# A change to a kernel

A Trainium2 kernel in Tile. Each change is traced through the code before it is run; then its result is given, and at the end why.

## The inputs

From the reference program:

~~~python
D_MODEL = 1024
BATCH = 1
SEQ = 512
DEPTH = 2
DEC_BATCH = 1
DEC_SEQ = 32
PAST_LEN = 256
CHUNK = 64
N_LEFT_CHUNKS = 8
N_BAND = N_LEFT_CHUNKS + 1
BAND_ROWS = N_LEFT_CHUNKS * CHUNK
HEAD_DIM = 64
N_HEADS_A = 8
W_A = N_HEADS_A * HEAD_DIM
REL_CLIP = 128
N_HEADS_B = 8
W_B = N_HEADS_B * HEAD_DIM
W_C = 512
N_BLOCKS_C = 8
BLOCK_C = W_C // N_BLOCKS_C
CONV_W = 4
LRU_C = 8.0
PLE_DIM = 256
N_BRANCH = 3
ROPE_BASE = 10000.0
ALPHA = (2 * DEPTH) ** 0.25
BETA = (8 * DEPTH) ** -0.25
LN_EPS = 1e-5
NEG_INF = -1e30
SPLITS = [W_A] * 4 + [W_B] * 4 + [W_C] * 2 + [D_MODEL] * 3
N_IN = sum(SPLITS)
kernel_name = 'hybrid_chunk_stream_encoder_step'
_drawn_inputs = setup_inputs
def setup_inputs(seed: int = 0) -> dict:
    key = jax.random.key(seed)
    ks = iter(jax.random.split(key, 32))
    def nrm(shape, scale):
        return jax.random.normal(next(ks), shape, jnp.float32) * scale
    rows = min(BAND_ROWS, PAST_LEN)
    a0 = jax.random.uniform(next(ks), (DEPTH, W_C), jnp.float32, 0.9, 0.999)
    sig = a0 ** (1.0 / LRU_C)
    return {
        'x_prompt': nrm((BATCH, SEQ, D_MODEL), 1.0),
        'x_sample': nrm((DEC_BATCH, DEC_SEQ, D_MODEL), 1.0),
        'p_prompt': nrm((DEPTH, BATCH, SEQ, PLE_DIM), 1.0),
        'p_sample': nrm((DEPTH, DEC_BATCH, DEC_SEQ, PLE_DIM), 1.0),
        'cache_k_a': nrm((DEPTH, DEC_BATCH, rows, N_HEADS_A, HEAD_DIM), 1.0),
        'cache_v_a': nrm((DEPTH, DEC_BATCH, rows, N_HEADS_A, HEAD_DIM), 1.0),
        'state_ret': nrm((DEPTH, DEC_BATCH, N_HEADS_B, HEAD_DIM, HEAD_DIM), 0.5),
        'state_conv': nrm((DEPTH, DEC_BATCH, CONV_W - 1, W_C), 1.0),
        'state_lru': nrm((DEPTH, DEC_BATCH, W_C), 0.5),
        'w_in': nrm((DEPTH, D_MODEL, N_IN), D_MODEL ** -0.5),
        'rel_table': nrm((DEPTH, N_HEADS_A, 2 * REL_CLIP + 1), 0.5),
        'gn_gain': 1.0 + nrm((DEPTH, W_B), 0.1),
        'conv_w': nrm((DEPTH, CONV_W, W_C), CONV_W ** -0.5),
        'conv_b': nrm((DEPTH, W_C), 0.02),
        'w_gate_a': nrm((DEPTH, N_BLOCKS_C, BLOCK_C, BLOCK_C), BLOCK_C ** -0.5),
        'b_gate_a': nrm((DEPTH, W_C), 0.02),
        'w_gate_x': nrm((DEPTH, N_BLOCKS_C, BLOCK_C, BLOCK_C), BLOCK_C ** -0.5),
        'b_gate_x': nrm((DEPTH, W_C), 0.02),
        'lru_lambda': jnp.log(sig) - jnp.log1p(-sig),
        'w_branch': nrm((DEPTH, N_BRANCH, W_A, D_MODEL), (W_A ** -0.5) * BETA),
        'w_out': nrm((DEPTH, D_MODEL, D_MODEL), (D_MODEL ** -0.5) * BETA),
        'ln_gain': 1.0 + nrm((DEPTH, D_MODEL), 0.05),
        'ln_bias': nrm((DEPTH, D_MODEL), 0.02),
        'w_ple': nrm((DEPTH, PLE_DIM, D_MODEL), PLE_DIM ** -0.5),
        'w_ple_gate': nrm((DEPTH, D_MODEL, D_MODEL), D_MODEL ** -0.5),
    }
def setup_inputs(seed=0):
    import zlib
    import numpy as np
    out = dict(_drawn_inputs(seed))
    spreads = {}
    factors = {'cache_k_a': 8.0,
     'cache_v_a': 7.447,
     'rel_table': 8.0,
     'gn_gain': 7.822,
     'b_gate_a': 8.0,
     'b_gate_x': 7.785}
    for name, (base, spread) in spreads.items():
        noise = np.random.default_rng([zlib.crc32(name.encode()), seed]).standard_normal(out[name].shape)
        drawn = base * np.exp(spread * noise) if base else spread * noise
        out[name] = jnp.asarray(drawn.astype(out[name].dtype))
    for name, factor in factors.items():
        out[name] = (out[name] * factor).astype(out[name].dtype)
    return out
~~~

## The kernel

This version passes the check below. Parts that the changes do not touch are left out, as marked.

~~~python
from contextlib import ExitStack
import numpy as np
import concourse.bass as bass
import concourse.tile as tile
from concourse import mybir
from concourse._compat import with_exitstack
F32 = mybir.dt.float32
F32R = mybir.dt.float32r
AF = mybir.ActivationFunctionType
ALU = mybir.AluOpType
MUL, ADD, SUB = ALU.mult, ALU.add, ALU.subtract
L = 2
D = 1024
NP, NS = 512, 32
N = NP + NS
H2 = N // 2
PAST = 256
HB = 64
ALPHA = float((2 * L) ** 0.25)
EPS = 1e-5
NEG = -1e30
BRANCH = {"A": 0, "B": 1, "C": 2}
# ... lines 23 to 37 left out
def blocks_of(kind):
    return 2 if kind == "pl" else 4 if kind[0] == "b" else 8
UNITS = layer_units()
BLOCKS = [(kind, t, k) for g in UNITS for k in range(blocks_of(g[0][0])) for kind, t in g]
NB = len(BLOCKS)
NCH = NB // 8
LEAD = 8
STEP = 6
IDLE = [0]
C_ID, C_O64, C_O1K, C_MK = 0, 128, 256, 384
C_COS, C_SIN = 512, 512 + N
C_XQ = C_SIN + N
C_XK = C_XQ + 4 * 128
C_G128, C_G32 = C_XK + 4 * 128, C_XK + 4 * 128 + 4
NC_ = C_G32 + 4
P_CW, P_CB, P_BA, P_BX, P_LAM, P_GN, P_LG, P_LB = 0, 16, 20, 24, 28, 32, 36, 44
P_SC, P_SL = 52, 64
P_WG, P_S0 = 68, 68 + 512
NPAR = P_S0 + 256
def constants():
# ... lines 58 to 65 left out
    c[:, C_COS:C_COS + N] = np.tile(np.cos(ang), (4, 1))
# ... lines 67 to 77 left out
    return c
def bc(ap, dims):
    return bass.AP(ap.tensor, ap.offset, [ap.ap[0], *dims])
@with_exitstack
def encoder(ctx: ExitStack, tc, xT, pT, W, RB, KC, VC, PAR, CST, o_y, o_k, o_v, o_rp, o_rs, o_cv, o_lr):
    nc = tc.nc
    V, S, G, T, Q = nc.vector, nc.scalar, nc.gpsimd, nc.tensor, nc.sync
    pool = lambda name, bufs, **k: ctx.enter_context(tc.tile_pool(name=name, bufs=bufs, **k))
    cp = pool("cp", 1)
    slab = pool("slab", 15)
    wr = pool("wr", 3)
    wp = pool("wp", LEAD // 2 + 3)
    tp_ = pool("tmp", 15)
    sm = pool("sm", 6)
    PS = bass.MemoryType.PSUM
    ps_mm = pool("ps_mm", 2, space=PS)
# ... lines 94 to 96 left out
    def sl(name, dt=F32, shape=(128, 4, N)):
        return slab.tile(list(shape), dt, tag="slab", name=name)
    def tmp(name, shape=(128, N)):
        return tp_.tile(list(shape), F32, tag="tmp", name=name)
    def psum(kind):
        if kind == "mm":
            return ps_mm.tile([128, 2, 512], F32, tag="mm", name="mm")
        return {"sc": ps_sc, "tp": ps_tp, "pv": ps_pv}[kind].tile([128, 512], F32, tag=kind, name=kind)
    cst = cp.tile([128, NC_], F32, name="cst")
    par = [cp.tile([128, NPAR], F32, name=f"par{l}") for l in range(L)]
    eps = cp.tile([128, 1], F32, name="eps")
    sp = cp.tile([128, 2, L, 4], F32, name="sp")
    ident = cst[:, C_ID:C_ID + 128]
    jobs = []
    clock = [0]
    def add(job, delay=1):
        jobs.append([job, clock[0] + delay])
    def tick():
        clock[0] += 1
        stream()
        for j in list(jobs):
            while j[1] <= clock[0]:
                d = next(j[0], None)
                if d is None:
                    jobs.remove(j)
                    break
                j[1] = clock[0] + d
    def need(env, key):
        while key not in env:
            assert jobs, key
            IDLE[0] += 1
            tick()
    raw, parts = {}, {}
    at = {"load": 0, "split": 0, "use": 0}
    def load(pieces=1):
        c = at["load"]
        if c < L * NCH:
            t = wr.tile([128, 8, 128], F32, tag="raw", name="raw")
            raw[c] = t
            for k in range(0, 8, 8 // pieces):
                Q.dma_start(out=t[:, k:k + 8 // pieces, :], in_=W[c // NCH, c % NCH, :, k:k + 8 // pieces, :])
            at["load"] += 1
    def stream():
        while at["split"] < L * NB and at["split"] <= at["use"] + LEAD:
            n = at["split"]
            t = raw[n // 8][:, n % 8:n % 8 + 2]
            h = wp.tile([128, 2, 128], F32R, tag="wh", name="wh")
            lo = wp.tile([128, 2, 128], F32R, tag="wl", name="wl")
            S.copy(h, t)
            V.tensor_tensor(lo, t, h.bitcast(F32), SUB)
            parts[n // 2] = (h, lo)
            at["split"] += 2
            if at["split"] % 8 == 0:
                load()
    def block(ps, xh, xl, first, last):
        n = at["use"]
        h, lo = parts[n // 2]
        for i, (w, x) in enumerate(((h, xh), (h, xl), (lo, xh))):
            for hf in range(2):
                T.matmul(ps[:, hf, :H2], lhsT=w[:, n % 2, :], rhs=x[:, hf * H2:(hf + 1) * H2],
                         start=first and i == 0, stop=last and i == 2)
        at["use"] += 1
    def halves(ap):
        return ap.rearrange("p (a b) -> p a b", a=2)
    def hilo(h, lo, src):
        S.copy(h, src)
        V.tensor_tensor(lo, src, h.bitcast(F32), SUB)
    st = {"xh": [sl("xh", F32R) for _ in range(2)], "xl": [sl("xl", F32R) for _ in range(2)]}
    x0 = [sl("x0") for _ in range(2)]
    ple_in = {}
    def ple_load(l, q):
        pr = sl("pr")
        ple_in[l] = (pr, sl("phl", F32R))
        q.dma_start(out=pr[:, 0:2], in_=pT[l])
    def ple_split(l):
        pr, p2 = ple_in[l]
        for k in range(2):
            hilo(p2[:, k], p2[:, 2 + k], pr[:, k])
    ple_load(0, S)
    load(4)
    for k in range(8):
        S.dma_start(out=x0[k // 4][:, k % 4], in_=xT[:, k])
    load()
    load()
    S.dma_start(out=par[0], in_=PAR[0])
    S.dma_start(out=cst, in_=CST)
    S.dma_start(out=par[1], in_=PAR[1])
    V.memset(eps, EPS)
    def decay_rates():
        t = tmp("rates", (128, 5, L, 4))
        lam, ng, e, z, acc = (t[:, i] for i in range(5))
        for l in range(L):
            V.tensor_copy(lam[:, l], par[l][:, P_LAM:P_LAM + 4])
        V.tensor_scalar(ng, lam, -1.0, None, MUL)
        V.tensor_tensor(z, lam, ng, ALU.max)
        S.activation(e, z, AF.Exp, scale=-1.0)
        V.tensor_scalar(z, e, 2.0, None, ADD)
        V.reciprocal(z, z)
        V.tensor_tensor(e, e, z, MUL)
        V.tensor_tensor(z, e, e, MUL)
        V.tensor_scalar(acc, z, 1.0 / 17, None, MUL)
        for q in (15, 13, 11, 9, 7, 5, 3):
            V.scalar_tensor_tensor(acc, acc, 1.0 / q, z, ADD, MUL)
        V.tensor_scalar(acc, acc, 1.0, 2.0, ADD, MUL)
        V.tensor_tensor(acc, acc, e, MUL)
        V.scalar_tensor_tensor(acc, ng, 0.0, acc, ALU.max, ADD)
        V.tensor_scalar(sp[:, 0], acc, 4.0, None, MUL)
        V.tensor_scalar(sp[:, 1], acc, -8.0, None, MUL)
    def layer(l, env, nxt):
        pa = par[l]
        def pcol(c, t):
            return pa[:, c + t:c + t + 1]
        def flip(dst, src, c0, rows, eng):
            tp = psum("tp")
            for t in range(4):
                T.transpose(tp[:rows, t * 128:(t + 1) * 128], src[:, t, c0:c0 + rows], ident)
            eng(dst, tp[:rows])
        def tok_steps(src, tok, toks):
            for c in range(5):
                flip(tok[:, c] if c < 4 else toks, src, c * 128, 128 if c < 4 else NS, S.copy)
                yield 3
        def bias_loads(p):
            for j in range(2):
                b = tmp("bias", (128, 512))
                Q.dma_start(out=b, in_=RB[l, 2 * p + j])
                G.memset(b[0:64, 448:512], NEG)
                env["bias", p, j] = b
        def va_job():
            tok, toks = sl("vatok", shape=(128, 4, 512)), tmp("vatoks", (NS, 512))
            yield from tok_steps(env["VA"], tok, toks)
            env["vatok"], env["vatoks"] = tok, toks
        def exps(x, sc, b):
            s = sm.tile([128, 4], F32, tag="sst", name="sst")
            V.tensor_tensor_reduce(out=x, in0=sc, in1=b, scale=-1.0, scalar=3e38, op0=ADD, op1=ALU.min,
                                   accum_out=s[:, 0:1])
            S.activation(x, x, AF.Exp, bias=s[:, 0:1], scale=-1.0, accum_out=s[:, 1:2])
            return x, s
        def norm(x, s):
            V.reciprocal(s[:, 2:3], s[:, 1:2])
            V.tensor_scalar(x, x, s[:, 2:3], None, MUL)
        def attn_job():
# ... lines 238 to 242 left out
            for p in range(4):
                while ("K", p) not in env:
                    yield 2
                for qs in ((0, 1), (2,), (3,)):
                    if qs[0] == 2 and p < 3:
                        bias_loads(p + 1)
                    add(attn_step(p, qs))
                    yield STEP
            yield 12
            env["ya1"] = True
        def attn_step(p, qs):
            QT, KT = env["QT"], env["KT"]
            xs, todo = [], []
            for j in range(2):
                r = slice(64 * j, 64 * j + 64)
                sc = psum("sc")
                x = tmp("sx", (128, 512))
                xs.append(x)
                o = 0
                now = []
                for i in qs:
                    n = (i + 1) * 128
                    T.matmul(sc[:, o:o + n], lhsT=QT[r, p, i * 128:i * 128 + 128], rhs=KT[r, p, :n])
                    now.append((x[:, o:o + n], sc[:, o:o + n], env["bias", p, j][:, 512 - n:]))
                    o += n
                if todo:
                    yield 1
                for a in todo:
                    norm(*a)
                todo = [exps(*a) for a in now]
                yield 2
            for a in todo:
                norm(*a)
            for j in range(2):
                tp = psum("tp")
                for c in range(0, o, 128):
                    T.transpose(tp[:, c:c + 128], xs[j][:, c:c + 128], ident)
                if j == 0:
                    pass
                (S.copy if j else V.tensor_copy)(xs[j][:, :o], tp[:, :o])
                yield 2
            yield 1
            if qs[0] == 0:
                env["pv"] = psum("pv")
            pv = env["pv"]
            o = 0
            for i in qs:
                for kt in range(i + 1):
                    for j in range(2):
                        h = 2 * p + j
                        T.matmul(pv[64 * j:64 * j + 64, i * 128:i * 128 + 128],
                                 lhsT=env["vatok"][:, kt, h * 64:h * 64 + 64], rhs=xs[j][:, o:o + 128],
                                 start=kt == 0, stop=kt == i)
                    o += 128
            if qs[-1] == 3:
                V.tensor_copy(env["ya"][:, p, :NP], pv)
        def sample_loads():
            t = sl("kvc", shape=(128, 4 * N))
            ks = t[:, :4 * (PAST + NS)].rearrange("p (a b) -> p a b", a=4)
            vc = t[:, 4 * (PAST + NS):].rearrange("p (a b) -> p a b", a=2)
            Q.dma_start(out=ks[:, :, :PAST], in_=KC[l])
            Q.dma_start(out=vc, in_=VC[l])
            env["ks"], env["vc"] = ks, vc
        def sample_job():
# ... lines 307 to 315 left out
            for j in range(2):
                r = slice(64 * j, 64 * j + 64)
                sc = psum("sc")
                for p in range(4):
                    T.matmul(sc[32 * p:32 * p + 32, :PAST + NS], lhsT=env["QT"][r, p, NP:], rhs=ks[r, p],
                             tile_position=(64 * j, 32 * p))
                xs.append(exps(tmp("sx", (128, PAST + NS)), sc[:, :PAST + NS], sb[j]))
                yield 3
            for x in xs:
                norm(*x)
            yield 2
            pts = []
            for j in range(2):
# ... lines 329 to 337 left out
                yield 3
            pv = psum("sc")
            for p in range(4):
                for kt in range(3):
# ... lines 342 to 352 left out
        def lru_tile(t):
            if t == 0:
                env["lru"] = [sl("lru_r"), sl("lru_i"), sl("lru_a")]
            R, I, _ = env["lru"]
            xrp = env["xrp"]
            xc = tmp("xc", (128, W547))
            S.activation(xc, xrp[:, t, 0:W547], AF.Identity, scale=pcol(P_CW, t), bias=pcol(P_CB, t))
            for j in range(1, 4):
                V.scalar_tensor_tensor(xc, xrp[:, t, j:j + W547], pcol(P_CW + 4 * j, t), xc, MUL, ADD)
            yield 4
            for g in range(2):
                ps, ps_ = psum("sc"), psum("pv")
                for b in range(2):
                    r = slice(64 * b, 64 * b + 64)
                    wg = pa[r, P_WG + (g * 4 + t) * 64:P_WG + (g * 4 + t + 1) * 64]
                    T.matmul(ps[r, :NP], lhsT=wg, rhs=xc[r, :NP])
                    T.matmul(ps_[r, :NS], lhsT=wg, rhs=xc[r, NP + 3:])
                d = (I if g else R)[:, t]
                b_ = pcol(P_BX if g else P_BA, t)
                S.activation(d[:, :NP], ps, AF.Sigmoid, bias=b_)
                S.activation(d[:, NP:], ps_[:, :NS], AF.Sigmoid, bias=b_)
                yield 3
            G.tensor_tensor(I[:, t, :NP], I[:, t, :NP], xc[:, :NP], MUL)
            G.tensor_tensor(I[:, t, NP:], I[:, t, NP:], xc[:, NP + 3:], MUL)
            if t == 3:
                env["gates"] = True
                add(lru_job())
        def lru_job():
            R, I, A = env["lru"]
# ... lines 382 to 393 left out
            S.activation(R, R, AF.Sqrt)
            yield 5
# ... lines 396 to 406 left out
        def rope_tile(key, t, x):
            a = env[key][:, t]
            sw = tmp("swap")
            for b in range(0, 128, 64):
                Q.dma_start(out=sw[b:b + 32], in_=a[b + 32:b + 64])
                Q.dma_start(out=sw[b + 32:b + 64], in_=a[b:b + 32])
            yield 6
            V.tensor_tensor(a, a, cst[:, C_COS:C_COS + N], MUL)
            G.tensor_tensor(sw, sw, cst[:, C_SIN:C_SIN + N], MUL)
            yield 3
            V.tensor_tensor(a, a, sw, ADD)
            w = cst[:, x + t * 128:x + (t + 1) * 128]
            e = a[:, :NP].rearrange("p (c i) -> p c i", c=4)
            G.tensor_tensor(e, e, bc(w, [[0, 4], [1, 128]]), MUL)
            G.tensor_tensor(a[:, NP:], a[:, NP:], w[:, :NS], MUL)
            yield 4
            env[key, t] = True
        def ret_job():
# ... lines 425 to 427 left out
            KB = env["KB"]
# ... lines 429 to 435 left out
            for c in range(5):
# ... lines 437 to 444 left out
                yield 2
            mu = sm.tile([128, 64], F32, tag="mu", name="mu", bufs=1)
            vh = vt.rearrange("p c (h e) -> p (c h) e", e=64)
            for c in range(4):
                V.tensor_reduce(mu[:, 8 * c:8 * c + 8], vh[:, 8 * c:8 * c + 8], mybir.AxisListType.X, ADD)
                yield 1
# ... lines 451 to 456 left out
            G.tensor_tensor(e3(vts), e3(vts), bc(mu[:NS, 32:40], [[1, 8], [0, 64]]), SUB)
# ... lines 458 to 460 left out
            for c in range(4):
# ... lines 462 to 465 left out
                yield 1
            V.tensor_tensor(kvs, kvs, s0, ADD)
            V.tensor_tensor(kvs, kvs, bc(cst[:, C_G32:C_G32 + 4], [[1, 4], [0, 64]]), MUL)
            yield 1
# ... lines 470 to 475 left out
            yield 1
            V.tensor_tensor(stc[:, :12], kv[:, :12], bc(smu[:, :12], [[1, 12], [0, 64]]), SUB)
            V.tensor_tensor(stc[:, 12:], s0, bc(smu[:, 12:], [[1, 4], [0, 64]]), SUB)
            while ("QB", 3) not in env or "ya1" not in env:
                yield 2
            QB = env["QB"]
# ... lines 482 to 492 left out
            for p in range(4):
                inn = []
                for j in range(2):
# ... lines 496 to 504 left out
                    yield 2
                yield 1
# ... lines 507 to 530 left out
            for t in range(4):
                add(group_norm(t), 1 + 4 * t)
        def group_norm(t):
            y = env["yb_"][:, t]
            sq = tmp("sq")
            S.activation(sq, y, AF.Square)
            yield 2
            ps = psum("sc"), psum("sc")
            for hf in range(2):
                T.matmul(ps[hf][:, :H2], lhsT=cst[:, C_O64:C_O64 + 128], rhs=sq[:, hf * H2:(hf + 1) * H2])
                S.activation(sq[:, hf * H2:(hf + 1) * H2], ps[hf][:, :H2], AF.Sqrt, bias=eps)
            for c in range(0, N, 136):
                yield 1
                V.reciprocal(sq[:, c:c + 136], sq[:, c:c + 136])
            yield 1
            G.tensor_tensor(y, y, sq, MUL)
            yield 2
            env["yb_", t] = True
            if t == 3:
                env["yb"] = env["yb_"]
        def ln_center():
            yield 3
            c = tmp("center")
            ps = psum("sc"), psum("sc")
            for hf in range(2):
                cols = slice(hf * H2, (hf + 1) * H2)
                T.matmul(ps[hf][:, :H2], lhsT=cst[:, C_O1K:C_O1K + 128], rhs=env["acc"][:, cols])
                S.mul(c[:, cols], ps[hf][:, :H2], 2.0)
            yield 2
            for f in (4, 5, 6, 7):
                r = env["r", f // 4][:, f % 4]
                G.tensor_tensor(r, r, c, SUB)
            s2 = env["s2p"] = tmp("s2p")
            for f in range(4):
                r = env["r", f // 4][:, f % 4]
                V.tensor_tensor(r, r, c, SUB)
                yield 2
                if f == 0:
                    S.activation(s2, r, AF.Square)
                else:
                    sq = tmp("sq")
                    S.activation(sq, r, AF.Square)
                    yield 2
                    G.tensor_tensor(s2, s2, sq, ADD)
            env["s2p1"] = True
        COLS = [(hf * H2 + (c if i < 2 else H2 - 128), hf * H2 + c, min(128, H2 - c), 0 if i < 2 else 128 - (H2 - c))
                for hf in range(2) for i, c in enumerate((0, 128, 256))]
        def ln_job():
            S1, S2 = env["s1"], env["s2"]
            ones = cst[:, C_O1K:C_O1K + 1]
            ps = psum("tp")
            for q, src in enumerate((S1, S2)):
                for s, (c0, _, _, _) in enumerate(COLS):
                    T.matmul(ps[:, 6 * q + s:6 * q + s + 1], lhsT=src[:, c0:c0 + 128], rhs=ones)
            w = sm.tile([128, 36], F32, tag="lnst", name="lnst", bufs=1)
            mu, e2, sq, A, B = (w[:, 6 * i:6 * i + 6] for i in range(5))
            V.tensor_copy(w[:, 0:12], ps[:, 0:12])
            V.tensor_tensor(sq, mu, mu, MUL)
            V.tensor_tensor(sq, e2, sq, SUB)
            S.activation(sq, sq, AF.Sqrt, bias=eps)
            V.reciprocal(A, sq)
            V.scalar_tensor_tensor(B, mu, -1.0, A, MUL, MUL)
            yield 2
            AB = tmp("lnA"), tmp("lnB")
            for q, src in enumerate((A, B)):
                pss = (psum("sc"), psum("sc")) if q == 0 else (psum("pv"), psum("tp"))
                for s, (_, d0, n, i0) in enumerate(COLS):
                    hf = s // 3
                    T.matmul(pss[hf][:, d0 - hf * H2:d0 - hf * H2 + n], lhsT=bc(src[:, s:s + 1], [[0, 128]]),
                             rhs=ident[:, i0:i0 + n])
                for hf in range(2):
                    (V.tensor_copy if q else S.copy)(AB[q][:, hf * H2:(hf + 1) * H2], pss[hf][:, :H2])
            yield 1
            for f in range(10):
                if f < 8:
                    r = env["r", f // 4][:, f % 4]
                    V.tensor_tensor(r, r, AB[0], MUL)
                    G.tensor_tensor(r, r, AB[1], ADD)
                if f >= 2:
                    a, b = (f - 2) // 4, (f - 2) % 4
                    r = env["r", a][:, b]
                    S.activation(r, r, AF.Identity, scale=pcol(P_LG, f - 2), bias=pcol(P_LB, f - 2))
                    if l + 1 < L:
                        hilo(st["xh"][a][:, b], st["xl"][a][:, b], r)
                        nxt["x", f - 2] = True
                    else:
                        Q.dma_start(out=o_y[:, f - 2], in_=r)
                if l + 1 < L:
                    yield 1
        KEY = {"qa": "QT", "ka": "KT", "va": "VA", "qb": "QB", "kb": "KB", "vb": "VB"}
        def evac(kind, t, ps):
            pv = ps[:, :, :H2]
            if kind in KEY:
# ... lines 624 to 640 left out
                if kind == "va" and t == 3:
                    add(va_job())
# ... lines 643 to 646 left out
            elif kind == "xr":
# ... lines 648 to 655 left out
                add(lru_tile(t))
# ... lines 657 to 703 left out
            elif kind == "pg":
                a, b = t // 4, t % 4
                r = env["r", a][:, b]
                sg = tmp("sg")
                S.activation(halves(sg), pv, AF.Sigmoid)
                V.tensor_tensor(sg, sg, env["ple", a][:, b], MUL)
                V.tensor_tensor(r, r, sg, ADD)
                if t == 0:
                    env["acc"] = tmp("acc")
                elif t == 1:
                    G.tensor_tensor(env["acc"], env["r", 0][:, 0], r, ADD)
                elif t < 4:
                    G.tensor_tensor(env["acc"], env["acc"], r, ADD)
                    if t == 3:
                        add(ln_center())
                elif t == 4:
                    env["s1"], env["s2"] = tmp("s1"), tmp("s2")
                    S.activation(env["s2"], r, AF.Square)
                else:
                    sq = tmp("sq")
                    S.activation(sq, r, AF.Square)
                    if t == 5:
                        G.tensor_tensor(env["s1"], env["r", 1][:, 0], r, ADD)
                    else:
                        (V if t == 7 else G).tensor_tensor(env["s1"], env["s1"], r, ADD)
                    V.tensor_tensor(env["s2"], env["s2"], sq, ADD)
                    if t == 6:
                        need(env, "s2p1")
                        V.tensor_tensor(env["s2"], env["s2"], env["s2p"], ADD)
                    if t == 7:
                        add(ln_job())
        p2 = ple_in[l][1]
        for group in UNITS:
# ... lines 737 to 739 left out
            if l + 1 < L and kind == "pg":
# ... lines 741 to 744 left out
            pss = [psum("mm") for _ in group]
# ... lines 746 to 762 left out
    def x_job(env):
        for k in range(8):
            a, b = k // 4, k % 4
            hilo(st["xh"][a][:, b], st["xl"][a][:, b], x0[a][:, b])
            env["x", k] = True
            yield 2
        decay_rates()
# ... lines 770 to 779 left out
def kernel(**inputs):
# ... lines 781 to 784 left out
    def feat(a, t):
        a = np.moveaxis(a, -1, 0)
        return np.moveaxis(a.reshape(t, 128, *a.shape[1:]), 0, 1)
    xT = feat(np.concatenate([g["x_prompt"][0], g["x_sample"][0]]), 8)
    pT = np.stack([feat(np.concatenate([g["p_prompt"][l, 0], g["p_sample"][l, 0]]), 2) for l in range(L)])
    W = np.empty((L, NCH, 128, 8, 128), f32)
    for l in range(L):
        for n, (kind, t, k) in enumerate(BLOCKS):
# ... lines 793 to 800 left out
    RB = np.ascontiguousarray(g["rel_table"][:, :, idx])
    KC = np.stack([feat(g["cache_k_a"][l, 0].reshape(PAST, 512), 4) for l in range(L)])
    VC = np.stack([g["cache_v_a"][l, 0].reshape(2, 128, 512).transpose(1, 0, 2) for l in range(L)])
    PAR = np.empty((L, 128, NPAR), f32)
# ... lines 805 to 821 left out
    for k in ins:
        ins[k] = np.ascontiguousarray(ins[k])
        args.append(nc.dram_tensor(f"in_{k}", ins[k].shape, F32, kind="ExternalInput").ap())
    for k, shape in outs.items():
        args.append(nc.dram_tensor(k, shape, F32, kind="ExternalOutput").ap())
# ... lines 827 to 829 left out
    def tok(a):
        return a.transpose(2, 1, 0).reshape(a.shape[2], -1)
    def both(a, n):
        return [np.stack([tok(a[l][:, :, s]).reshape(1, -1, *n) for l in range(L)])
                for s in (slice(0, a.shape[3] * NP // N), slice(a.shape[3] * NP // N, None))]
# ... lines 835 to 842 left out
~~~

## The check

Each version is built for the chip and then run in the instruction-level simulator with its race detector on. The run must end, and the outputs must be finite and agree with the reference within bounds. A version can fail by a data race, a semaphore race, a deadlock, NaN or inf, wrong values, a read of memory that it has not written, or a refusal by the build. The simulator fills memory that was never written with NaN and refuses most reads of bytes that still belong to an earlier tile. Tile gives a tile its slot at its first write; tiles of one tag take their slots in the order in which the code first writes them, while other ready work may be reordered; a deadlock over slots is found when the kernel is built.

## Change 1, to the kernel above

~~~diff
--- before.py
+++ after.py
@@ -41,8 +41,10 @@
 BLOCKS = [(kind, t, k) for g in UNITS for k in range(blocks_of(g[0][0])) for kind, t in g]
 NB = len(BLOCKS)
 NCH = NB // 8
+AT = {k: BLOCKS.index((k, 0, 0)) for k in ("xr", "pg")}
 LEAD = 8
-STEP = 6
+STEP = 8
+HELD = 4
 IDLE = [0]
 C_ID, C_O64, C_O1K, C_MK = 0, 128, 256, 384
 C_COS, C_SIN = 512, 512 + N
@@ -106,6 +108,7 @@
     par = [cp.tile([128, NPAR], F32, name=f"par{l}") for l in range(L)]
     eps = cp.tile([128, 1], F32, name="eps")
     sp = cp.tile([128, 2, L, 4], F32, name="sp")
+    warm = cp.tile([128, 1], F32, name="warm")
     ident = cst[:, C_ID:C_ID + 128]
     jobs = []
     clock = [0]
@@ -126,7 +129,7 @@
             assert jobs, key
             IDLE[0] += 1
             tick()
-    raw, parts = {}, {}
+    raw, parts, held = {}, {}, {}
     at = {"load": 0, "split": 0, "use": 0}
     def load(pieces=1):
         c = at["load"]
@@ -137,25 +140,36 @@
                 Q.dma_start(out=t[:, k:k + 8 // pieces, :], in_=W[c // NCH, c % NCH, :, k:k + 8 // pieces, :])
             at["load"] += 1
     def stream():
-        while at["split"] < L * NB and at["split"] <= at["use"] + LEAD:
+        u = at["use"]
+        ahead = u + LEAD
+        if u % NB >= AT["pg"] and u // NB < L - 1:
+            ahead = max(ahead, min((u // NB + 1) * NB + AT["xr"] + 15, ahead + (u % NB - AT["pg"]) // 2))
+        while at["split"] < L * NB and at["split"] <= ahead:
             n = at["split"]
             t = raw[n // 8][:, n % 8:n % 8 + 2]
-            h = wp.tile([128, 2, 128], F32R, tag="wh", name="wh")
-            lo = wp.tile([128, 2, 128], F32R, tag="wl", name="wl")
+            kind, f, k = BLOCKS[n % NB]
+            if n >= NB and n % NB < AT["xr"] + 16 or n >= (L - 1) * NB and kind == "pg" and f >= HELD:
+                if n % 8 == 0:
+                    held[n // 8] = sl("held", F32R, (128, 2, 8, 128))
+                h, lo = (held[n // 8][:, i, n % 8:n % 8 + 2] for i in range(2))
+            else:
+                h = wp.tile([128, 2, 128], F32R, tag="wh", name="wh")
+                lo = wp.tile([128, 2, 128], F32R, tag="wl", name="wl")
             S.copy(h, t)
             V.tensor_tensor(lo, t, h.bitcast(F32), SUB)
             parts[n // 2] = (h, lo)
             at["split"] += 2
             if at["split"] % 8 == 0:
                 load()
-    def block(ps, xh, xl, first, last):
-        n = at["use"]
+    def block(ps, xh, xl, first, last, hfs=(0, 1), n=None):
+        if n is None:
+            n = at["use"]
+            at["use"] += 1
         h, lo = parts[n // 2]
         for i, (w, x) in enumerate(((h, xh), (h, xl), (lo, xh))):
-            for hf in range(2):
+            for hf in hfs:
                 T.matmul(ps[:, hf, :H2], lhsT=w[:, n % 2, :], rhs=x[:, hf * H2:(hf + 1) * H2],
                          start=first and i == 0, stop=last and i == 2)
-        at["use"] += 1
     def halves(ap):
         return ap.rearrange("p (a b) -> p a b", a=2)
     def hilo(h, lo, src):
@@ -167,21 +181,23 @@
     def ple_load(l, q):
         pr = sl("pr")
         ple_in[l] = (pr, sl("phl", F32R))
-        q.dma_start(out=pr[:, 0:2], in_=pT[l])
+        for k in range(2):
+            q.dma_start(out=pr[:, k], in_=pT[l, :, k])
     def ple_split(l):
         pr, p2 = ple_in[l]
         for k in range(2):
             hilo(p2[:, k], p2[:, 2 + k], pr[:, k])
+    V.memset(eps, EPS)
     ple_load(0, S)
-    load(4)
-    for k in range(8):
-        S.dma_start(out=x0[k // 4][:, k % 4], in_=xT[:, k])
-    load()
-    load()
-    S.dma_start(out=par[0], in_=PAR[0])
-    S.dma_start(out=cst, in_=CST)
-    S.dma_start(out=par[1], in_=PAR[1])
-    V.memset(eps, EPS)
+    load(2)
+    S.copy(warm, eps)
+    for k in range(0, 8, 2):
+        Q.dma_start(out=x0[k // 4][:, k % 4:k % 4 + 2], in_=xT[:, k:k + 2])
+        if k < 4:
+            load()
+    Q.dma_start(out=par[0], in_=PAR[0])
+    Q.dma_start(out=cst, in_=CST)
+    Q.dma_start(out=par[1], in_=PAR[1])
     def decay_rates():
         t = tmp("rates", (128, 5, L, 4))
         lam, ng, e, z, acc = (t[:, i] for i in range(5))
@@ -248,7 +264,7 @@
                         bias_loads(p + 1)
                     add(attn_step(p, qs))
                     yield STEP
-            yield 12
+            yield 16
             env["ya1"] = True
         def attn_step(p, qs):
             QT, KT = env["QT"], env["KT"]
@@ -273,15 +289,13 @@
                 yield 2
             for a in todo:
                 norm(*a)
+            yield 2
             for j in range(2):
                 tp = psum("tp")
                 for c in range(0, o, 128):
                     T.transpose(tp[:, c:c + 128], xs[j][:, c:c + 128], ident)
-                if j == 0:
-                    pass
                 (S.copy if j else V.tensor_copy)(xs[j][:, :o], tp[:, :o])
-                yield 2
-            yield 1
+                yield 3
             if qs[0] == 0:
                 env["pv"] = psum("pv")
             pv = env["pv"]
@@ -320,10 +334,10 @@
                     T.matmul(sc[32 * p:32 * p + 32, :PAST + NS], lhsT=env["QT"][r, p, NP:], rhs=ks[r, p],
                              tile_position=(64 * j, 32 * p))
                 xs.append(exps(tmp("sx", (128, PAST + NS)), sc[:, :PAST + NS], sb[j]))
-                yield 3
+                yield 4
             for x in xs:
                 norm(*x)
-            yield 2
+            yield 4
             pts = []
             for j in range(2):
                 x = xs[j][0]
@@ -335,7 +349,7 @@
                 S.copy(x[:, :256], tp[:, :256])
                 S.copy(x[:NS, 256:], tp[:NS, 256:384])
                 pts.append(x)
-                yield 3
+                yield 4
             pv = psum("sc")
             for p in range(4):
                 for kt in range(3):
@@ -359,7 +373,7 @@
             S.activation(xc, xrp[:, t, 0:W547], AF.Identity, scale=pcol(P_CW, t), bias=pcol(P_CB, t))
             for j in range(1, 4):
                 V.scalar_tensor_tensor(xc, xrp[:, t, j:j + W547], pcol(P_CW + 4 * j, t), xc, MUL, ADD)
-            yield 4
+            yield 7
             for g in range(2):
                 ps, ps_ = psum("sc"), psum("pv")
                 for b in range(2):
@@ -371,7 +385,7 @@
                 b_ = pcol(P_BX if g else P_BA, t)
                 S.activation(d[:, :NP], ps, AF.Sigmoid, bias=b_)
                 S.activation(d[:, NP:], ps_[:, :NS], AF.Sigmoid, bias=b_)
-                yield 3
+                yield 4
             G.tensor_tensor(I[:, t, :NP], I[:, t, :NP], xc[:, :NP], MUL)
             G.tensor_tensor(I[:, t, NP:], I[:, t, NP:], xc[:, NP + 3:], MUL)
             if t == 3:
@@ -391,8 +405,9 @@
                 V.tensor_scalar(a, r, -1.0, 1.0, MUL, ADD)
                 V.scalar_tensor_tensor(r, a, 1.0, r, ADD, MUL)
                 yield 3
-            S.activation(R, R, AF.Sqrt)
-            yield 5
+            for t in range(4):
+                S.activation(R[:, t], R[:, t], AF.Sqrt)
+                yield 2
             for t in range(4):
                 G.tensor_tensor(R[:, t], R[:, t], I[:, t], MUL)
                 yield 3
@@ -442,18 +457,19 @@
                                  lhsT=kt[:, c, hs] if c < 4 else kts[:, hs],
                                  rhs=vt[:, c, hs] if c < 4 else vts[:, hs], tile_position=(0, 64 * j))
                 S.copy(kv[:, 4 * c:4 * c + 4] if c < 4 else kvs, ps[:, :256].rearrange("p (a b) -> p a b", a=4))
-                yield 2
+                yield 3
             mu = sm.tile([128, 64], F32, tag="mu", name="mu", bufs=1)
             vh = vt.rearrange("p c (h e) -> p (c h) e", e=64)
             for c in range(4):
                 V.tensor_reduce(mu[:, 8 * c:8 * c + 8], vh[:, 8 * c:8 * c + 8], mybir.AxisListType.X, ADD)
-                yield 1
+                yield 3
             V.tensor_reduce(mu[:NS, 32:40], e3(vts), mybir.AxisListType.X, ADD)
             V.tensor_scalar(mu[:, :32], mu[:, :32], 1.0 / 64, None, MUL)
             V.tensor_scalar(mu[:NS, 32:40], mu[:NS, 32:40], 1.0 / 64, None, MUL)
             for c in range(4):
                 e = vh[:, 8 * c:8 * c + 8]
                 G.tensor_tensor(e, e, bc(mu[:, 8 * c:8 * c + 8], [[1, 8], [0, 64]]), SUB)
+                yield 2
             G.tensor_tensor(e3(vts), e3(vts), bc(mu[:NS, 32:40], [[1, 8], [0, 64]]), SUB)
             yield 2
             g128 = bc(cst[:, C_G128:C_G128 + 4], [[1, 4], [0, 64]])
@@ -463,19 +479,20 @@
                 if c:
                     V.tensor_tensor(e, e, kv[:, 4 * c - 4:4 * c], ADD)
                 V.tensor_tensor(e, e, g128, MUL)
-                yield 1
+                yield 3
             V.tensor_tensor(kvs, kvs, s0, ADD)
             V.tensor_tensor(kvs, kvs, bc(cst[:, C_G32:C_G32 + 4], [[1, 4], [0, 64]]), MUL)
-            yield 1
+            yield 3
             Q.dma_start(out=o_rp[l], in_=kv[:, 12:16])
             Q.dma_start(out=o_rs[l], in_=kvs)
             smu = mu[:, 40:56]
             V.tensor_reduce(smu[:, :12], kv[:, :12], mybir.AxisListType.X, ADD)
             V.tensor_reduce(smu[:, 12:], s0, mybir.AxisListType.X, ADD)
             V.tensor_scalar(smu, smu, 1.0 / 64, None, MUL)
-            yield 1
+            yield 3
             V.tensor_tensor(stc[:, :12], kv[:, :12], bc(smu[:, :12], [[1, 12], [0, 64]]), SUB)
             V.tensor_tensor(stc[:, 12:], s0, bc(smu[:, 12:], [[1, 4], [0, 64]]), SUB)
+            yield 6
             while ("QB", 3) not in env or "ya1" not in env:
                 yield 2
             QB = env["QB"]
@@ -502,8 +519,8 @@
                     V.tensor_tensor(x.rearrange("p (c i) -> p c i", c=4), sc.rearrange("p (c i) -> p c i", c=4),
                                     bc(mask, [[0, 4], [1, 128]]), MUL)
                     inn.append(x)
-                    yield 2
-                yield 1
+                    yield 3
+                yield 3
                 pv = psum("pv")
                 for c in range(4):
                     cc = slice(c * 128, c * 128 + 128)
@@ -529,7 +546,7 @@
             yield 2
             env["yb_"] = QB
             for t in range(4):
-                add(group_norm(t), 1 + 4 * t)
+                add(group_norm(t), 1 + 8 * t)
         def group_norm(t):
             y = env["yb_"][:, t]
             sq = tmp("sq")
@@ -548,77 +565,90 @@
             env["yb_", t] = True
             if t == 3:
                 env["yb"] = env["yb_"]
+        def span(hf):
+            return slice(0, N) if hf is None else slice(hf * H2, (hf + 1) * H2)
+        def hfs_(hf):
+            return (0, 1) if hf is None else (hf,)
+        def rt(f, hf):
+            return env["r", f // 4][:, f % 4, span(hf)]
         def ln_center():
             yield 3
-            c = tmp("center")
-            ps = psum("sc"), psum("sc")
-            for hf in range(2):
-                cols = slice(hf * H2, (hf + 1) * H2)
-                T.matmul(ps[hf][:, :H2], lhsT=cst[:, C_O1K:C_O1K + 128], rhs=env["acc"][:, cols])
-                S.mul(c[:, cols], ps[hf][:, :H2], 2.0)
-            yield 2
-            for f in (4, 5, 6, 7):
-                r = env["r", f // 4][:, f % 4]
-                G.tensor_tensor(r, r, c, SUB)
-            s2 = env["s2p"] = tmp("s2p")
-            for f in range(4):
-                r = env["r", f // 4][:, f % 4]
-                V.tensor_tensor(r, r, c, SUB)
+            c, s2 = tmp("center"), env["s2p"]
+            for h in range(2):
+                ps = psum("sc")
+                T.matmul(ps[:, :H2], lhsT=cst[:, C_O1K:C_O1K + 128], rhs=env["acc"][:, span(h)])
+                S.mul(c[:, span(h)], ps[:, :H2], 4.0)
+            yield 2
+            for f in (2, 3, 4, 5, 6, 7, 0, 1):
+                (V if f < 4 else G).tensor_tensor(rt(f, None), rt(f, None), c, SUB)
+                if f == 2:
+                    env["center"] = True
+            yield 2
+            S.activation(s2, rt(0, None), AF.Square)
+            sq = tmp("sq")
+            S.activation(sq, rt(1, None), AF.Square)
+            yield 2
+            G.tensor_tensor(s2, s2, sq, ADD)
+            for f in range(2):
+                V.tensor_scalar(rt(f, None), rt(f, None), pcol(P_LG, f), None, MUL)
                 yield 2
-                if f == 0:
-                    S.activation(s2, r, AF.Square)
-                else:
-                    sq = tmp("sq")
-                    S.activation(sq, r, AF.Square)
-                    yield 2
-                    G.tensor_tensor(s2, s2, sq, ADD)
-            env["s2p1"] = True
-        COLS = [(hf * H2 + (c if i < 2 else H2 - 128), hf * H2 + c, min(128, H2 - c), 0 if i < 2 else 128 - (H2 - c))
-                for hf in range(2) for i, c in enumerate((0, 128, 256))]
-        def ln_job():
-            S1, S2 = env["s1"], env["s2"]
+        PIECES = [(c if i < 2 else H2 - 128, c, min(128, H2 - c), 0 if i < 2 else 128 - (H2 - c))
+                  for i, c in enumerate((0, 128, 256))]
+        def ln_job(hf):
             ones = cst[:, C_O1K:C_O1K + 1]
+            hs = hfs_(hf)
+            ns = 3 * len(hs)
             ps = psum("tp")
-            for q, src in enumerate((S1, S2)):
-                for s, (c0, _, _, _) in enumerate(COLS):
-                    T.matmul(ps[:, 6 * q + s:6 * q + s + 1], lhsT=src[:, c0:c0 + 128], rhs=ones)
+            for q, src in enumerate((env["s1"], env["s2"])):
+                for h in hs:
+                    for i, (c0, _, _, _) in enumerate(PIECES):
+                        s = ns * q + (3 * h if hf is None else 0) + i
+                        T.matmul(ps[:, s:s + 1], lhsT=src[:, h * H2 + c0:h * H2 + c0 + 128], rhs=ones)
             w = sm.tile([128, 36], F32, tag="lnst", name="lnst", bufs=1)
-            mu, e2, sq, A, B = (w[:, 6 * i:6 * i + 6] for i in range(5))
-            V.tensor_copy(w[:, 0:12], ps[:, 0:12])
+            mu, e2, sq, A, B = (w[:, ns * i:ns * i + ns] for i in range(5))
+            V.tensor_copy(w[:, 0:2 * ns], ps[:, 0:2 * ns])
             V.tensor_tensor(sq, mu, mu, MUL)
             V.tensor_tensor(sq, e2, sq, SUB)
             S.activation(sq, sq, AF.Sqrt, bias=eps)
             V.reciprocal(A, sq)
             V.scalar_tensor_tensor(B, mu, -1.0, A, MUL, MUL)
-            yield 2
+            yield 4 if hf == 0 else 2
             AB = tmp("lnA"), tmp("lnB")
             for q, src in enumerate((A, B)):
-                pss = (psum("sc"), psum("sc")) if q == 0 else (psum("pv"), psum("tp"))
-                for s, (_, d0, n, i0) in enumerate(COLS):
-                    hf = s // 3
-                    T.matmul(pss[hf][:, d0 - hf * H2:d0 - hf * H2 + n], lhsT=bc(src[:, s:s + 1], [[0, 128]]),
-                             rhs=ident[:, i0:i0 + n])
-                for hf in range(2):
-                    (V.tensor_copy if q else S.copy)(AB[q][:, hf * H2:(hf + 1) * H2], pss[hf][:, :H2])
+                for h in hs:
+                    ps = psum("sc" if q == 0 else "pv" if h == 0 else "tp")
+                    for i, (_, d0, n, i0) in enumerate(PIECES):
+                        s = (3 * h if hf is None else 0) + i
+                        T.matmul(ps[:, d0:d0 + n], lhsT=bc(src[:, s:s + 1], [[0, 128]]), rhs=ident[:, i0:i0 + n])
+                    (V.tensor_copy if q else S.copy)(AB[q][:, span(h)], ps[:, :H2])
+            A, B = AB[0][:, span(hf)], AB[1][:, span(hf)]
             yield 1
+            for f in range(2, 8):
+                G.tensor_tensor(rt(f, hf), rt(f, hf), A, MUL)
             for f in range(10):
                 if f < 8:
-                    r = env["r", f // 4][:, f % 4]
-                    V.tensor_tensor(r, r, AB[0], MUL)
-                    G.tensor_tensor(r, r, AB[1], ADD)
-                if f >= 2:
-                    a, b = (f - 2) // 4, (f - 2) % 4
-                    r = env["r", a][:, b]
-                    S.activation(r, r, AF.Identity, scale=pcol(P_LG, f - 2), bias=pcol(P_LB, f - 2))
-                    if l + 1 < L:
-                        hilo(st["xh"][a][:, b], st["xl"][a][:, b], r)
-                        nxt["x", f - 2] = True
-                    else:
-                        Q.dma_start(out=o_y[:, f - 2], in_=r)
+                    r = rt(f, hf)
+                    if f < 2:
+                        V.tensor_tensor(r, r, A, MUL)
+                    V.scalar_tensor_tensor(r, B, pcol(P_LG, f), r, MUL, ADD)
                 if l + 1 < L:
+                    if 0 < f < 9:
+                        e = f - 1
+                        h, lo = st["xh"][e // 4][:, e % 4], st["xl"][e // 4][:, e % 4]
+                        r, b = rt(e, hf), pcol(P_LB, e)
+                        S.activation(h, r, AF.Identity, bias=b)
+                        V.scalar_tensor_tensor(lo, r, b, h.bitcast(F32), ADD, SUB)
+                        nxt["x", e] = True
+                    yield 1
+                elif f >= 2 if hf == 0 else f < 8:
+                    e = f - 2 if hf == 0 else f
+                    r = rt(e, hf)
+                    S.activation(r, r, AF.Identity, bias=pcol(P_LB, e))
+                    Q.dma_start(out=o_y[:, e, span(hf)], in_=r)
+                if hf == 0:
                     yield 1
         KEY = {"qa": "QT", "ka": "KT", "va": "VA", "qb": "QB", "kb": "KB", "vb": "VB"}
-        def evac(kind, t, ps):
+        def evac(kind, t, ps, hf=None):
             pv = ps[:, :, :H2]
             if kind in KEY:
                 key = KEY[kind]
@@ -639,7 +669,7 @@
                 if t == 3 and kind in ("ka", "va"):
                     Q.dma_start(out=(o_k if kind == "ka" else o_v)[l], in_=env[key])
                 if kind == "va" and t == 3:
-                    add(va_job())
+                    add(va_job(), 4)
                 if kind in ("qb", "kb"):
                     add(rope_tile(key, t, C_XQ if kind == "qb" else C_XK))
                 if kind == "vb" and t == 3:
@@ -653,7 +683,7 @@
                 S.copy(xrp[:, t, 3:3 + H2], ps[:, 0, :H2])
                 S.copy(xrp[:, t, 3 + H2:3 + NP], ps[:, 1, :NP - H2])
                 S.copy(xrp[:, t, NP + 6:], ps[:, 1, NP - H2:H2])
-                add(lru_tile(t))
+                add(lru_tile(t), 8 if t == 1 else 2)
             elif kind in ("za", "zb", "zc"):
                 for f in {"za": ("ya1", "ya2"), "zb": ("yb",), "zc": ("yc",)}[kind]:
                     need(env, f)
@@ -702,36 +732,53 @@
                 V.scalar_tensor_tensor(r, xl_.bitcast(F32), ALPHA, r, MUL, ADD)
                 hilo(xh_, xl_, r)
             elif kind == "pg":
-                a, b = t // 4, t % 4
-                r = env["r", a][:, b]
-                sg = tmp("sg")
-                S.activation(halves(sg), pv, AF.Sigmoid)
-                V.tensor_tensor(sg, sg, env["ple", a][:, b], MUL)
-                V.tensor_tensor(r, r, sg, ADD)
-                if t == 0:
-                    env["acc"] = tmp("acc")
-                elif t == 1:
-                    G.tensor_tensor(env["acc"], env["r", 0][:, 0], r, ADD)
-                elif t < 4:
-                    G.tensor_tensor(env["acc"], env["acc"], r, ADD)
-                    if t == 3:
-                        add(ln_center())
-                elif t == 4:
-                    env["s1"], env["s2"] = tmp("s1"), tmp("s2")
-                    S.activation(env["s2"], r, AF.Square)
+                if t == 7 and hf != 0:
+                    for _ in gate(t, ps, hf):
+                        pass
                 else:
-                    sq = tmp("sq")
-                    S.activation(sq, r, AF.Square)
-                    if t == 5:
-                        G.tensor_tensor(env["s1"], env["r", 1][:, 0], r, ADD)
-                    else:
-                        (V if t == 7 else G).tensor_tensor(env["s1"], env["s1"], r, ADD)
-                    V.tensor_tensor(env["s2"], env["s2"], sq, ADD)
-                    if t == 6:
-                        need(env, "s2p1")
-                        V.tensor_tensor(env["s2"], env["s2"], env["s2p"], ADD)
-                    if t == 7:
-                        add(ln_job())
+                    add(gate(t, ps, hf), 0)
+        def gate(t, ps, hf):
+            r = rt(t, hf)
+            sg = tmp("sg")[:, span(hf)]
+            if hf is None:
+                S.activation(halves(sg), ps[:, :, :H2], AF.Sigmoid)
+            else:
+                S.activation(sg, ps[:, hf, :H2], AF.Sigmoid)
+            if t == 7 and hf is None:
+                S.activation(warm, eps, AF.Sqrt)
+            yield 1
+            V.tensor_tensor(sg, sg, env["ple", t // 4][:, t % 4, span(hf)], MUL)
+            V.tensor_tensor(r, r, sg, ADD)
+            for k in ("acc", "s1", "s2", "s2p"):
+                if k not in env:
+                    env[k] = tmp(k)
+            s1, s2 = (env[k][:, span(hf)] for k in ("s1", "s2"))
+            if t == 1:
+                V.tensor_tensor(env["acc"], rt(0, hf), r, ADD)
+                add(ln_center())
+            if t < 2:
+                return
+            yield 2 if hf is None else 1
+            sq = s2 if t == 2 else tmp("sq")[:, span(hf)]
+            S.activation(sq, r, AF.Square)
+            if t == 3:
+                G.tensor_tensor(s1, rt(2, hf), r, ADD)
+            elif t > 3:
+                (G if hf is None and t < 7 else V).tensor_tensor(s1, s1, r, ADD)
+            yield 1
+            if t > 2:
+                V.tensor_tensor(s2, s2, sq, ADD)
+            if t == 7:
+                if hf == 1:
+                    S.activation(warm, eps, AF.Sqrt)
+                add(ln_job(hf), 0 if hf == 1 else 1)
+            yield 1
+            if t == 6:
+                V.tensor_tensor(s2, s2, env["s2p"][:, span(hf)], ADD)
+            for f in () if t == 2 else (t - 1,) if t < 7 else (6, 7):
+                e = None if f < HELD else hf
+                if hf != 1 or f >= HELD:
+                    V.tensor_scalar(rt(f, e), rt(f, e), pcol(P_LG, f), None, MUL)
         p2 = ple_in[l][1]
         for group in UNITS:
             kind, t = group[0]
@@ -742,6 +789,8 @@
                     ple_load(l + 1, Q)
                 if t == 2:
                     ple_split(l + 1)
+            if l == L - 1 and kind == "pg" and t >= HELD:
+                break
             pss = [psum("mm") for _ in group]
             nk = blocks_of(kind)
             for k in range(nk):
@@ -760,6 +809,16 @@
                     block(ps, xh, xl, k == 0, k == nk - 1)
             for (kind, t), ps in zip(group, pss):
                 evac(kind, t, ps)
+        first = at["use"]
+        for hf in range(2 if l == L - 1 else 0):
+            for f in range(HELD, 8):
+                ps = psum("mm")
+                for k in range(8):
+                    if k % 2 == 0:
+                        tick()
+                    block(ps, st["xh"][k // 4][:, k % 4], st["xl"][k // 4][:, k % 4], k == 0, k == 7, (hf,),
+                          first + (f - HELD) * 8 + k if hf else None)
+                evac("pg", f, ps, hf)
     def x_job(env):
         for k in range(8):
             a, b = k // 4, k % 4
~~~

### Trace

1. The hunks in order.
- Constants: `AT`, `STEP` 8, `HELD` 4.
- `cp` gains `warm` [128,1]; `held` is a new dict.
- `stream` looks further ahead and puts some weight pairs in `slab` tiles named `held`.
- `block` takes `hfs` and `n`.
- The prologue moves loads to `Q`, splits the `pr` load, merges the `x0` loads in pairs, and writes `eps` earlier.
- Yields grow in attention, sample, LRU and retention, and the group norm jobs start further apart; the LRU `Sqrt` is split by tile.
- `ln_center`, `ln_job` and `PIECES` are rewritten. `evac` gets `hf`; the `pg` work becomes the job `gate`.
- The last layer's `pg` tiles 4 to 7 run in a tail, one column half at a time.

2. Prologue. `load(2)` plus `load()` at k=0 and k=2 makes three raw chunks, and `wr` has 3 slots. The `x0` pairs k=0,2,4,6 cover slots 0:2, 2:4 of tile 0 and then of tile 1. `pr[:, k]` receives `pT[l, :, k]` for k=0,1, exactly what `ple_split` reads. `V.memset(eps, EPS)` precedes `S.copy(warm, eps)`. `cst` and `par` are written before `decay_rates` and every other traced reader. All bytes that are read have a writer.

3. Held weights. A `held` tile is 2*8*128*4 = 8192 bytes against 4*544*4 = 8704 for a slab tile of the default shape, so the slot size does not grow. The view `held[...][:, i, n % 8:n % 8 + 2]` has shape [128,2,128], like a `wp` tile. Block n reads `w[:, n % 2, :]` from `parts[n // 2]`, so indexing is unchanged. Is `held[n // 8]` made before use? The first range begins at NB, and weight storage counts `NCH = NB // 8` chunks, so it starts on a chunk. The second starts at `AT["pg"] + 32`; its alignment rests on `layer_units`, left out.

4. Slab pressure. Late in layer 1 the long-lived slabs are xh/xl (4), `r` (2), `ple` (2) and four held chunks: 12 of 15. Around the layer boundary the number of early chunks depends on `AT["xr"]`, also left out. The printed lines show no cycle there.

5. Tail blocks. Half 0 advances `use` by 32. Half 1 passes `first + (f - HELD) * 8 + k`, the same blocks. The held tiles persist because both passes read them, whereas `wp`'s 7 slots could not hold all of these pairs at once. Each half starts with `start=first and i == 0` in its own bank `ps[:, hf]`. `gate` reads only `ps[:, hf, :H2]`, so unwritten banks are not read. `mm` has two slots; a gate queued with delay 0 emits its sigmoid at the next tick, before the next unit's first block, so the slot can come free.

6. Algebra of centering. The old factor 2.0 over four tiles gave sum/512. Now `acc` holds tiles 0 and 1 and the factor is 4.0: sum/256, the mean of those two. Their centered sum is zero, so `s1` needs only tiles 2 to 7: t=3 writes `rt(2) + r`, and t=4..7 add. `s2` gets tile 2's square directly, then t=3..7, plus `s2p` for tiles 0 and 1. Complete.

7. `env["center"]` is set but no printed line reads it. Could tile 2 be squared before centering? With evac(1) at clock C, gate(1) emits at C+1 and C+2 and adds `ln_center`, which resumes at C+3, C+6 and C+8, where it subtracts. Even with only 4 ticks per unit, gate(2) starts at C+5, adds at C+6 and squares at C+8. `ln_center` is earlier in `jobs`, so its subtraction is traced first. With more ticks there is more room. The PLE add and the subtraction commute.

8. Is `s2p` in `s2` before `ln_job`? In the tail, evac(6,1) at E gives gate(6,1) steps at E+1..E+5; `s2p` is added at E+5. evac(7,1) at E+4 runs gate(7) at once and adds `ln_job` with delay 0. At tick E+5 gate(6) stands earlier in `jobs` and finishes first. For half 0, gate(7,0) is itself a job and is later still.

9. Same question in layer 0, `hf` None. gate(6) steps fall at E+1, E+2, E+4, E+5, E+6, and `s2p` joins at E+6. gate(7) runs at once at evac(7), and `ln_job` starts one tick later. With U ticks per main unit that is E+U+1. U=4 would read `s2` at E+5, too early, and the variance would lack tiles 0 and 1. U of 5 or more is sound: at E+6 gate(6) is ahead in the list. The main loop's tick line is left out. The tail's `k % 2` tick belongs to half-width blocks, so it does not fix U for full ones; one tick per full block (U=8) would be the same pace. This stays the most exposed place.

10. Gain scaling. Tile f is multiplied by `P_LG` in gate(f+1)'s last step, after `s1` and its square read it: r2 is read at gate(3)'s third step and scaled at its fifth. Tiles 6 and 7 are scaled in gate(7), 0 and 1 in `ln_center`. At the half boundary f=3 < HELD is scaled full width at `hf` 0 and skipped at `hf` 1; tiles 4 to 7 are scaled per half. Each is scaled once.

11. `ln_job`. `w` has 36 columns, and ns=6 ends at 30. Columns s = ns*q + 3h + i match the broadcast index 3h+i; for one half s = i. The result is r*g*A + B*g, then + b. The `lo` form (r + b) - h equals the old split. The condition `f >= 2 if hf == 0 else f < 8` covers e=0..7 both times. `lnst` with one buffer: ln_job(0)'s last use comes 4 ticks after its start, before ln_job(1) starts.

12. Operand legality. GpSimd gets only SBUF tiles (`r`, `A`, `s1`, `c` among them); PSUM is read by ScalarE and VectorE only, as the Trainium skill's PSUM page requires. `hilo`-like writes go to F32R tiles via ScalarE and VectorE, as before. The split `Sqrt` covers t=0..3 before the multiplies by I.

13. Weighing. The arithmetic, slots, banks and first writes close on the printed lines. The riskiest new access is the read of `s2` in layer 0's `ln_job`; the tail's counterpart closes by `jobs` order, and layer 0's closes if a full unit ticks at least five times, on a line left out. The forecast is a pass, with wrong values the main alternative.

Verdict before the run: it passes the check (chance of passing: 64 in 100).

### Result

The version deadlocked.

~~~text
DeadlockException: Deadlock detected!
Tile raw_7738 (needed by I-7739, InstDMACopy from kernel.py::140) is waiting for a slot of tag 'raw' (without tag= or offset=, a tile's tag is its name) of pool 'wr' (bufs=3); all of that tag's slots are held by raw_7551, raw_7609, raw_7686.
Tile mm_7827 (needed by I-7832, InstMatmult from kernel.py::171) is waiting for a slot of tag 'mm' (without tag= or offset=, a tile's tag is its name) of pool 'ps_mm' (bufs=2); all of that tag's slots are held by mm_7658, mm_7746.
Tile wh_7734 (needed by I-7736, InstTensorCopy from kernel.py::158) is waiting for a slot of tag 'wh' (without tag= or offset=, a tile's tag is its name) of pool 'wp' (bufs=7); all of that tag's slots are held by wh_7630, wh_7640, wh_7659, wh_7682, wh_7694, wh_7707, wh_7724.
If the tiles on a line above must be live at the same time, raise bufs= for their tag or give some of them another tag.
  line 886, in kernel: with tile.TileContext(nc) as tc:
~~~

## Trying a fix

`wh_7734` waits for one of seven `wh` slots, `mm_7827` for one of two `mm` slots, and `raw_7738` for the chunk that `wh_7734` still has to split. The change's `(u % NB - AT["pg"]) // 2` lets `stream` outrun `LEAD` in layer 0's `pg`, although those blocks still go to `wp`. Likely with one tick per block, unit 3 reaches pair 27. That needs pair 20's slot, which unit 5 frees. Unit 5 (`mm_7827`) needs `mm_7658`, whose sigmoid is traced in `gate` after the waiting `S.copy(h, t)` and stands behind it on ScalarE. The `wp` pairs must stay within `LEAD`, while the early `held` chunks keep the longer reach. A deeper `wp` of about 14 would cost roughly 14 KiB per partition, so the loop condition is the place.

~~~diff
--- before.py
+++ after.py
@@ -145,5 +145,5 @@
         if u % NB >= AT["pg"] and u // NB < L - 1:
             ahead = max(ahead, min((u // NB + 1) * NB + AT["xr"] + 15, ahead + (u % NB - AT["pg"]) // 2))
-        while at["split"] < L * NB and at["split"] <= ahead:
+        while at["split"] < L * NB and at["split"] <= (ahead if at["split"] % NB < AT["xr"] + 16 else u + LEAD):
             n = at["split"]
             t = raw[n // 8][:, n % 8:n % 8 + 2]
~~~

A `wp` pair is now split at most `LEAD` blocks ahead: five pairs span that window against seven slots, so every slot it needs is freed by work already traced. The early `held` chunks now come in a burst near the end of layer 0's `pg`, with about six slab slots free; their number rests on `AT["xr"]`, which is left out. A slab cycle, or a second fault in the rewritten normalisation that the deadlock hid, is the remaining risk, smaller than the case for a pass. Chance of passing: 73 in 100.

The patched version passed the check.

The run confirms that the `wp` look-ahead was the fault and that the new bound cures it; the patched version was not run on a chip. It adds no ordering edge. It gives up the gradual start on layer 1's chunks: they now begin once the splits have passed layer 0's last block. A `wp` of about 14 slots is another place to mend only if another pool gives up the room; untested. The tick rate and the free slab slots were guesses at left-out lines.

## Why change 1 failed

The rule that decides the case comes from the code and the message: the slot a tile asks for must be freed by work that does not itself wait for something issued later on the asking engine. Before the change the bound `at["use"] + LEAD` gave this. It kept at most five pairs in the window against seven slots, so the reused slot belonged to a pair whose matmuls were already written.

On a chip. The build stops while the instructions are being ordered, so no program exists and nothing reaches a chip.

The trace in hindsight. Step 13 went wrong, and steps 3 and 4 fell short. Step 3 took up the size, indexing and alignment of the held tiles only. Step 4 counted only the slab slots, so its finding of no cycle does not reach `wp`. Step 13 was false when it said that the slots close on the printed lines. The condition `n >= NB and ...` sends layer 0's `pg` blocks to `wp`, whose seven slots the longer look-ahead outruns. No step ran `ahead` by hand: at u = AT["pg"] + 31 it reaches 23 blocks, against the 14 that seven slots hold.

That `pg` has 64 blocks follows from eight tiles of eight blocks. That they end a layer is suggested by the tail after the unit loop, so the sum could be formed.

Step 5 checked the two `mm` slots only in the tail, not together with `wp` in layer 0. Step 9's doubt, that `ln_job` might read `s2` early, was left open on the tick rate. The patch does not touch those lines and the patched version passed, so the doubt did not show as a fault.

To carry over. When a change lets a producer run further ahead, compute the largest distance for each pool it writes and check that the reader freeing the reused slot is issued before the request, or at least waits, directly or through other work, for nothing that is issued later on the requesting engine. Here that wait ran through a PSUM slot.
